# A change to a kernel

A Trainium2 kernel in Tile. Each change is traced through the code before it is run; then its result is given, and at the end why.

## The inputs

From the reference program:

~~~python
D_MODEL = 2048
BATCH = 1
SEQ = 512
DEPTH = 1
DEC_BATCH = 8
DEC_SEQ = 4
PAST_LEN = 2048
PAGE_SIZE = 128
HEAD_DIM = 64
D_CONV = D_MODEL // 2
N_HEADS = (D_MODEL // 2) // HEAD_DIM
D_ATTN = N_HEADS * HEAD_DIM
D_MIX = D_CONV + D_ATTN
CONV_A_WIDTH = 31
DIL_PATTERNS = ((128, 1), (512, 4), (2048, 16))
WIN_MAX = max(w for w, _ in DIL_PATTERNS)
ROPE_THETA = 10000.0
D_FF = 5632
FFN_CONV_WIDTH = 3
EPS = 1e-6
NEG_INF = -1e30
kernel_name = 'hymba_conformer_dilated_convffn_step'
_drawn_inputs = setup_inputs
def setup_inputs(seed: int = 0) -> dict:
    key = jax.random.key(seed)
    ks = jax.random.split(key, 26)
    def nrm(k, shape, s):
        return jax.random.normal(k, shape, jnp.float32) * s
    wb = min(WIN_MAX, PAST_LEN)
    L = DEPTH
    return {
        'x_prompt': nrm(ks[0], (BATCH, SEQ, D_MODEL), 1.0),
        'x_sample': nrm(ks[1], (DEC_BATCH, DEC_SEQ, D_MODEL), 1.0),
        'cache_win_k': nrm(ks[2], (L, DEC_BATCH, wb, N_HEADS, HEAD_DIM), 1.0),
        'cache_win_v': nrm(ks[3], (L, DEC_BATCH, wb, N_HEADS, HEAD_DIM), 1.0),
        'state_conv_a': nrm(ks[4], (L, DEC_BATCH, CONV_A_WIDTH - 1, D_CONV), 0.5),
        'state_ffn_conv': nrm(ks[5], (L, DEC_BATCH, FFN_CONV_WIDTH - 1, 2 * D_FF), 0.5),
        'c_prompt': nrm(ks[6], (BATCH, D_MODEL), 1.0),
        'c_sample': nrm(ks[7], (DEC_BATCH, D_MODEL), 1.0),
        'norm_mix_g': 1.0 + nrm(ks[8], (L, D_MODEL), 0.02),
        'norm_ffn_g': 1.0 + nrm(ks[9], (L, D_MODEL), 0.02),
        'w_ada': nrm(ks[10], (L, D_MODEL, 6 * D_MODEL), 0.5 * D_MODEL ** -0.5),
        'b_ada': nrm(ks[11], (L, 6 * D_MODEL), 0.02),
        'w_in': nrm(ks[12], (L, D_MODEL, 2 * D_CONV + 3 * D_ATTN), D_MODEL ** -0.5),
        'conv_a_w': nrm(ks[13], (L, CONV_A_WIDTH, D_CONV), CONV_A_WIDTH ** -0.5),
        'conv_a_b': nrm(ks[14], (L, D_CONV), 0.02),
        'ln_a_g': 1.0 + nrm(ks[15], (L, D_CONV), 0.02),
        'ln_a_b': nrm(ks[16], (L, D_CONV), 0.02),
        'q_norm_g': 1.0 + nrm(ks[17], (L, HEAD_DIM), 0.02),
        'k_norm_g': 1.0 + nrm(ks[18], (L, HEAD_DIM), 0.02),
        'w_out': nrm(ks[19], (L, D_MIX, D_MODEL), D_MIX ** -0.5),
        'w_up': nrm(ks[20], (L, D_MODEL, 2 * D_FF), D_MODEL ** -0.5),
        'ffn_conv_w': nrm(ks[21], (L, FFN_CONV_WIDTH, 2 * D_FF), FFN_CONV_WIDTH ** -0.5),
        'ffn_conv_b': nrm(ks[22], (L, 2 * D_FF), 0.02),
        'w_down': nrm(ks[23], (L, D_FF, D_MODEL), D_FF ** -0.5),
    }
def setup_inputs(seed=0):
    import zlib
    import numpy as np
    out = dict(_drawn_inputs(seed))
    spreads = {}
    factors = {'norm_mix_g': 2.77,
     'norm_ffn_g': 2.921,
     'conv_a_b': 8.0,
     'ln_a_g': 8.0,
     'ln_a_b': 8.0,
     'q_norm_g': 8.0,
     'k_norm_g': 2.839,
     'ffn_conv_b': 8.0}
    for name, (base, spread) in spreads.items():
        noise = np.random.default_rng([zlib.crc32(name.encode()), seed]).standard_normal(out[name].shape)
        drawn = base * np.exp(spread * noise) if base else spread * noise
        out[name] = __import__('jax').numpy.asarray(drawn.astype(out[name].dtype))
    for name, factor in factors.items():
        out[name] = (out[name] * factor).astype(out[name].dtype)
    return out
~~~

## The kernel

This version passes the check below. Parts that the changes do not touch are left out, as marked.

~~~python
from collections import deque
from contextlib import ExitStack
from functools import partial
from itertools import chain
import numpy as np
import concourse.bass as bass
import concourse.tile as tile
from concourse import mybir
F32 = mybir.dt.float32
F32R = mybir.dt.float32r
AF = mybir.ActivationFunctionType
ALU = mybir.AluOpType
AX = mybir.AxisListType
PSUM = bass.MemoryType.PSUM
P = 128
D = 2048
KT = D // P
SEQ = 512
DB = 8
DT = 4
HALF = 272
HP = 256
HS = 16
N_HEADS = 16
HD = 64
NP = N_HEADS // 2
DC = 1024
CT = DC // P
W_CONV = 31
D_FF = 5632
FT = D_FF // P
UT = 2 * FT
PAST = 2048
EPS = 1e-6
NEG = -1e30
PATTERNS = ((128, 1), (512, 4), (2048, 16))
NOLD = 896
NKEY = NOLD + DB * DT
USEG = 2 + SEQ
UW = USEG + DB * (2 + DT)
UN = UW - 2
CHUNK = 4
NCHUNK = FT // CHUNK
RAW_W = 3
RAW_S = 4
W_BUFS = 5
T_BUFS = 4
QKR = 4
XB = 1
RATE = 2.4
FRATE = 4
TAPS = 3
SIDE2 = 4
PLAN = "h1 a2 h2 a3 h3 a4 h4 a5 h5 a6 a7 h6 m s q7 n v7"
RAW_G = 12
Q = 8
YM = 2
NFIRST = 8
FIRST = ((0, 1), (1, 1), (2, 2), (4, 2), (6, 2), (8, 2), (10, 2), (12, 2), (14, 2))
ADA_STAGES = ([(k, 16 + k, n) for k, n in FIRST] + [(32, 36, 4), (40, 44, 4)] +
              [(48 + k, 64 + k, 4) for k in (0, 4, 8, 12)] + [(80, 84, 4), (88, 92, 4)])
VISITS = ([(f % CHUNK, max(0, f + 1 - CHUNK), min(f + 1, CHUNK)) for f in range(FT)] +
          [(g, FT - CHUNK + g + 1, CHUNK - 1 - g) for g in range(CHUNK - 1)])
D2D = (PAST - DT) * DC // 8
OFF_IDENT, OFF_ONES, OFF_BLK = 0, 128, 256
OFF_HMASK = 384
C_SMALL = 392
C_ROPE = 2 * 2 * HALF
C_PM = 4 * P
C_SM = NKEY
def sample_positions():
    pos = np.arange(PAST)
    keep = (pos >= PAST - 512) | (pos % 16 < DT)
    return pos[keep]
def log_mult(delta):
    m = np.zeros(delta.shape, np.int64)
    for window, dil in PATTERNS:
        m += (delta >= 0) & (delta <= window) & (delta % dil == 0)
    return np.where(m > 0, 8.0 * np.log(np.maximum(m, 1)), NEG).astype(np.float32)
def token_positions():
    s = np.tile(PAST + np.arange(DT), DB // 2)
    return np.concatenate([np.arange(256), s, np.arange(256, 512), s])
def constants():
# ... lines 84 to 93 left out
    rope = np.concatenate([np.tile(cos, (4, 1)), np.tile(np.concatenate([-sin, sin]), (2, 1))], axis=1)
# ... lines 95 to 103 left out
def build(ctx, tc, A):
    nc = tc.nc
    def pool(name, bufs=1, space=None, side=None, to=ctx):
        kw = {"name": name, "bufs": bufs}
        if space is not None:
            kw["space"] = space
        if side is not None:
            kw["side"] = side
        return to.enter_context(tc.tile_pool(**kw))
    pers = pool("pers")
    wp = pool("wp")
    hx = ctx.enter_context(ExitStack())
# ... lines 116 to 120 left out
    def f32(p, shape, name, **kw):
        return p.tile(shape, F32, name=name, **kw)
    def main_ps():
        return ps_main.tile([P, 2, 512], F32, name="acc")
    def halves(t):
        return t[:, :, 0:HALF]
    def pv(t):
        return t[:, :, 0:HP]
    def sv(t):
        return t[:, :, HP:HALF]
    def sv4(t):
        return t[:, :, HP:HALF].rearrange("p c (b t) -> p c b t", t=DT)
    def strided(view, dims):
        return bass.AP(view.tensor, view.offset, [list(view.ap[0])] + dims)
    def per_batch(ap):
        return ap.rearrange("p (c b o) -> p c b o", c=2, o=1).broadcast_to([P, 2, DB // 2, DT])
# ... lines 137 to 155 left out
    modT = f32(pers, [P, 96, 9], "modT")
    SH1, SC1, G1, SH2, SC2, G2 = (16 * i for i in range(6))
    silc = cin
    silu_ins = nc.scalar.activation(silc, cin, AF.Silu).ins
    def raw_tile():
        return rs.tile([P, 1024], F32, name="raw_s", bufs=RAW_S)
    def load_w(src):
        raw = wp.tile([P, 1024], F32, name="raw_w", bufs=RAW_W)
        ins = nc.sync.dma_start(raw, src).ins
        return raw.rearrange("p (u a m) -> p u a m", u=2, m=P), ins
    def split_w(r3):
        hi = wp.tile([P, 4, P], F32R, name="whi", bufs=3)
        lo = wp.tile([P, 4, P], F32R, name="wlo", bufs=3)
        pace[0] = split(hi, lo, r3)
        return hi, lo
    def mm3(out, whi, wlo, xhi, xlo, start, stop):
        prods = ((whi, xhi), (whi, xlo), (wlo, xhi))
        for i, (w, x) in enumerate(prods):
            for c in range(2):
                nc.tensor.matmul(out[:, c, 0:HALF], lhsT=w, rhs=x[:, c, :],
                                 start=start and i == 0, stop=stop and i == 2)
    def mm_unit(out, src, xhi, xlo, k0, start, stop):
        raw, ins = load_w(src)
        for u in range(2):
            hi, lo = split_w(raw[:, u])
            tick(TAPS)
            for a in range(4):
                k = 4 * u + a
                mm3(out, hi[:, a, :], lo[:, a, :], xhi[:, k0 + k], xlo[:, k0 + k],
                    start and k == 0, stop and k == 7)
        return ins
    def mm_pair_unit(outs, src, xhi, xlo, k0, start, stop):
        raw, _ = load_w(src)
        for u in range(2):
            hi, lo = split_w(raw[:, u])
            for a in range(4):
                k = 2 * u + a // 2
                mm3(outs[a % 2], hi[:, a, :], lo[:, a, :], xhi[:, k0 + k], xlo[:, k0 + k],
                    start and k == 0, stop and k == 3)
    def run(*gens):
        for g in gens:
            for _ in g:
                pass
# ... lines 199 to 203 left out
    def tick(n):
        credit[0] = min(credit[0] + n, len(background))
        while credit[0] >= 1:
            credit[0] -= 1
            with tc.issue_after(pace[0]):
                background.popleft()()
    def interleave(main, side, rate):
        due = 0.0
        for n, _ in enumerate(main):
            if n % 2:
                next(pend[0], None)
            due += rate
            while due >= 1.0:
                due -= 1.0
                next(side, None)
    def ada_loads(s, get):
        n = ADA_STAGES[s][2]
        for i in range(KT * n // 4):
            t = get()
            nc.sync.dma_start(t, A[f"w_ada{s}"][i])
            yield t
    def ada_stage(psp, tmp, s, loaded=None, banks=None):
        t_a, t_b, n = ADA_STAGES[s]
        groups, w = min(4, 2 * n), P * max(1, n // 2)
        per = 1024 // (groups * w)
        ps = banks[0] if banks is not None else psp.tile([P, 512], F32, name="x", bufs=XB)
        loaded = loaded or ada_loads(s, raw_tile)
        for i in range(KT // per):
            t = next(loaded)
            for k in range(per):
                kt = per * i + k
                for j in range(groups):
                    c = w * (groups * k + j)
                    nc.tensor.matmul(ps[32 * j:32 * j + 9, 0:w], lhsT=silc[:, kt, :], rhs=t[:, c:c + w],
                                     start=kt == 0, stop=kt == KT - 1)
            yield
        st = tmp.tile([P, 256], F32, name="ast", bufs=1)
        nc.gpsimd.memset(st[:, 0:w], 0.0)
        for j in range(groups):
            copy = nc.scalar.copy if j % 2 else nc.vector.tensor_copy
            copy(st[32 * j:32 * j + 9, 0:w], ps[32 * j:32 * j + 9, 0:w])
        pt = banks[1] if banks is not None else psp.tile([P, 512], F32, name="m")
        ns, nj = w // P, groups // 2
        for q in range(ns):
            nc.tensor.transpose(pt[:, q * P:(q + 1) * P], st[:, q * P:(q + 1) * P], ident)
        pt_v = pt[:, 0:w].rearrange("p (s j x) -> p j s x", s=ns, x=32)
        for u, t0 in enumerate((t_a, t_b)):
            nc.vector.tensor_tensor(
                modT[:, t0:t0 + n, :].rearrange("p (j s) r -> p j s r", j=nj),
                pt_v[:, nj * u:nj * u + nj, :, 0:9],
                b_ada[:, t0:t0 + n].rearrange("p (j s o) -> p j s o", j=nj, o=1).broadcast_to([P, nj, ns, 9]),
                op=ALU.add)
    def scale_fold(base, gains, k0, n):
        m = modT[:, base + k0:base + k0 + n, :]
        nc.vector.scalar_tensor_tensor(
            m, m, 1.0, gains[:, k0:k0 + n].rearrange("p (k o) -> p k o", o=1).broadcast_to([P, n, 9]),
            op0=ALU.add, op1=ALU.mult)
    def wtile(tmp):
        return tmp.tile([P, 2, HALF], F32, name="w", bufs=W_BUFS)
    def newton(dst, r, v, tmp, add, mul):
        a = wtile(tmp)
        nc.vector.scalar_tensor_tensor(a, v, add, r, op0=ALU.add, op1=ALU.mult)
        nc.vector.scalar_tensor_tensor(a, a, mul, r, op0=ALU.mult, op1=ALU.mult)
        nc.vector.scalar_tensor_tensor(dst, a, 1.5, r, op0=ALU.add, op1=ALU.mult)
    def rstd_from(ps, n, tmp, dst):
        r = wtile(tmp)
        nc.scalar.activation(r, halves(ps), AF.Ln, bias=eps_t[:, 0:1], scale=1.0 / n)
        nc.scalar.activation(r, r, AF.Exp, scale=-0.5)
        newton(dst, r, halves(ps), tmp, n * EPS, -0.5 / n)
    def sumsq(acc, src, tmp, first):
        if first:
            nc.scalar.activation(acc, src, AF.Square)
        else:
            sq = wtile(tmp)
            nc.scalar.activation(sq, src, AF.Square)
            nc.vector.tensor_tensor(acc, acc, sq, op=ALU.add)
    def ones_sum(ps, w, src, start=True, stop=True):
        for c in range(2):
            nc.tensor.matmul(ps[:, c, 0:HALF], lhsT=w, rhs=src[:, c, :], start=start, stop=stop)
    def modulated(xk, rstd, sc, sh, hi, lo, xn):
        nc.vector.tensor_tensor(xn, xk, rstd, op=ALU.mult)
        nc.scalar.activation(pv(xn), pv(xn), AF.Identity, bias=modT[:, sh, 0:1], scale=modT[:, sc, 0:1])
        nc.vector.tensor_tensor(sv4(xn), sv4(xn), per_batch(modT[:, sc, 1:9]), op=ALU.mult)
        nc.vector.tensor_tensor(sv4(xn), sv4(xn), per_batch(modT[:, sh, 1:9]), op=ALU.add)
        if hi is None:
            return
        nc.scalar.copy(hi, xn)
        nc.vector.tensor_tensor(lo, xn, hi.bitcast(F32), op=ALU.subtract)
    def gated_add(dst, ps, gate, tmp):
        nc.vector.scalar_tensor_tensor(pv(dst), pv(ps), modT[:, gate, 0:1], pv(dst),
                                       op0=ALU.mult, op1=ALU.add)
        t = tmp.tile([P, 2, HS], F32, name="tg", bufs=2)
        nc.vector.tensor_tensor(t.rearrange("p c (b t) -> p c b t", t=DT), sv4(ps),
                                per_batch(modT[:, gate, 1:9]), op=ALU.mult)
        nc.vector.tensor_tensor(sv(dst), sv(dst), t, op=ALU.add)
    def split(hi, lo, src):
        nc.scalar.copy(hi, src)
        return nc.vector.tensor_tensor(lo, src, hi.bitcast(F32), op=ALU.subtract).ins
    def hl_tiles():
        return (hlp.tile([P, KT, 2, HALF], F32R, name="hhi"), hlp.tile([P, KT, 2, HALF], F32R, name="hlo"))
    def half_tile():
        return halfp.tile([P, 8, 2, HALF], F32, name="half")
    mid = ctx.enter_context(ExitStack())
    psm = pool("psm", bufs=4 - XB, space=PSUM, to=mid)
    with tc.issue_after(silu_ins):
        nc.scalar.preload_act_table_set("natural_log_exp_and_others")
    b1 = mid.enter_context(ExitStack())
    rs = pool("rs", to=b1)
    wk = pool("wk", bufs=4, to=b1)
    w_in = A["w_in"]
    rope = f32(wk, [P, 2, 2, HALF], "rope", bufs=1)
# ... lines 315 to 321 left out
    def qkr_tile():
        return wk.tile([P, 2, HALF], F32, name="qkr", bufs=QKR)
# ... lines 324 to 335 left out
        ins = nc.scalar.activation(sq, xh[k // 8][:, k % 8], AF.Square).ins
# ... lines 337 to 339 left out
    with tc.issue_after(ins):
        nc.scalar.dma_start(rope, A["c_rope"])
        nc.scalar.dma_start(pm, A["c_pm"])
    def first_tile(t, blocks, k0, n):
        ps = main_ps()
        for a, (hi, lo) in enumerate(blocks):
            mm3(ps, hi, lo, xhi_k(k0 + a), xlo_k(k0 + a), a == 0, a == n - 1)
        if k0 == 0:
            nc.scalar.copy(part[:, t], halves(ps))
        else:
            nc.vector.tensor_tensor(part[:, t], halves(ps), part[:, t], op=ALU.add)
    def xhi_k(k):
        return hhi[:, k]
    def xlo_k(k):
        return hlo[:, k]
    def first_tiles(s, k0, n):
        for g in range(n):
            raw, _ = load_w(A[f"w_in0_{s}"][g])
            for u in range(2):
                hi, lo = split_w(raw[:, u])
                for j in range(4 // n):
                    first_tile((8 // n) * g + (4 // n) * u + j,
                               [(hi[:, n * j + a, :], lo[:, n * j + a, :]) for a in range(n)], k0, n)
                yield
# ... lines 364 to 374 left out
    def qk_tile(src, n, dst_new, hp):
# ... lines 376 to 383 left out
        for c in range(2):
            s_ps = psm.tile([P, 512], F32, name="m")
# ... lines 386 to 388 left out
        nc.scalar.activation(r, r, AF.Exp, scale=-0.5)
# ... lines 390 to 400 left out
    def attn_prompt(hp, qr, kr, vt):
        rows = [slice(HD * par, HD * par + HD) for par in range(2)]
        for qi in range(4):
            n = P * (qi + 1)
            shared = qi < 2
            def m_tile():
                return psm.tile([P, 512], F32, name="m")
            def t_tile():
                return wk.tile([P, 512], F32, name="t2k", bufs=T_BUFS)
# ... lines 410 to 421 left out
            for par, s_ps in enumerate(sps):
                p = both[:, 256 * par:256 * par + 256] if shared else t_tile()
                st = wk.tile([P, 3], F32, name="st", bufs=8)
# ... lines 425 to 456 left out
    def project(t):
        if t < 4:
            return part[:, t]
        ps = main_ps()
        mm_unit(ps, w_in[t, 0], hhi, hlo, 0, True, False)
        yield
        mm_unit(ps, w_in[t, 1], hhi, hlo, 8, False, True)
        src = wtile(wk)
        nc.scalar.copy(src, halves(ps))
        yield
        return src
    early = {}
    def q_part(hp):
        src = yield from project(3 * hp)
        early[hp] = qk_tile(src, 0, qs, hp)
    def qk_pair(hp):
        if hp not in early:
            yield from q_part(hp)
        qr = early.pop(hp)
        src = yield from project(3 * hp + 1)
        kr = qk_tile(src, 1, kn, hp)
        nc.scalar.dma_start(A["o_k_p"][hp], pv(kr))
        early[hp] = qr, kr
        heads_qk.add(hp)
    def v_part(hp):
# ... lines 482 to 485 left out
        vt = wk.tile([P, 4, P], F32, name="vt", bufs=1)
        t_ps = psm.tile([P, 512], F32, name="m")
# ... lines 488 to 494 left out
    def qkv(hp):
        return chain(qk_pair(hp), v_part(hp))
    def finish_attention():
        yield from pend[0]
    def ada_rest(stages, psp, tmp):
        for s in stages:
            yield from ada_stage(psp, tmp, s)
    def gate_tile(ps_g):
        sig = wtile(wk)
        sig_ins = nc.scalar.activation(sig, halves(ps_g), AF.Sigmoid).ins
        with tc.issue_after(sig_ins):
            nc.scalar.preload_act_table_set("natural_log_exp_and_others")
        return sig
    def conv_tile(i, ps_v, sig, g_p=None, g_s=None):
        if g_p is None:
            g_p = r2p.tile([P, 30 + SEQ], F32, name="g_p", bufs=2)
            g_s = r2p.tile([P, DB, 30 + DT], F32, name="g_s", bufs=2)
# ... lines 512 to 518 left out
        def win(j):
            return g_p[:, j:j + SEQ].rearrange("p (c n) -> p c n", c=2)
        def tap(j):
            nc.vector.scalar_tensor_tensor(pa, win(j), cw[:, i, j:j + 1], pa, op0=ALU.mult, op1=ALU.add)
        def sample(c):
            pr = wk.tile([P, 4, DT, W_CONV + 1], F32, name="t2k", bufs=T_BUFS)
            win_s = strided(g_s[:, 4 * c:4 * c + 4, :], [[30 + DT, 4], [1, DT], [1, W_CONV]])
            taps = cw[:, i, 0:W_CONV].rearrange("p (a o j) -> p a o j", a=1, o=1).broadcast_to([P, 4, DT, W_CONV])
            nc.vector.tensor_tensor(pr[:, :, :, 0:W_CONV], win_s, taps, op=ALU.mult)
            nc.vector.tensor_reduce(sv4(acc)[:, c], pr[:, :, :, 0:W_CONV], axis=AX.X, op=ALU.add)
            if c:
                nc.vector.tensor_scalar(sv(acc), sv(acc), cw[:, i, W_CONV:W_CONV + 1], None, op0=ALU.add)
                nc.scalar.dma_start(A["o_ca_s"][i], g_s)
        nc.scalar.activation(pa, win(0), AF.Identity, bias=cw[:, i, W_CONV:W_CONV + 1], scale=cw[:, i, 0:1])
        nc.scalar.dma_start(A["o_ca_p"][i], g_p[:, SEQ:])
        background.extend(partial(sample, c) for c in range(2))
        background.extend(partial(tap, j) for j in range(1, W_CONV))
        if i:
            background.append(lambda: nc.gpsimd.tensor_tensor(asum, acc, asum if i > 1 else mixA[:, 0], op=ALU.add))
    def conv_group(i):
        sig = None
        for t in (1, 0):
            ps = main_ps()
            for h in range(2):
                mm_unit(ps, w_in[24 + 2 * i + t, h], hhi, hlo, 8 * h, h == 0, h == 1)
                if h and t:
                    sig = gate_tile(ps)
                elif h:
                    conv_tile(i, ps, sig)
                yield
    hk = NOLD // 2
    def attn_sample(j):
        while not {2 * j, 2 * j + 1} <= heads_qk:
            yield
        qb = r2p.tile([P, DB, 2, 32], F32, name="qb")
# ... lines 554 to 561 left out
        p = r2p.tile([P, NKEY], F32, name="p")
        st = wk.tile([P, 6], F32, name="sst", bufs=2)
        for h in range(2):
            w = hk + 32 * h
            s_ps = psm.tile([P, 512], F32, name="x", bufs=XB)
# ... lines 567 to 587 left out
        nc.scalar.activation(p, p, AF.Exp, bias=st[:, 3:4], scale=0.125, accum_out=st[:, 4:5])
# ... lines 589 to 591 left out
        o_ps = psm.tile([P, 512], F32, name="x", bufs=XB)
        for kt in range(8):
            w = P if kt < 7 else 32
            if kt == 4:
                while not {2 * j, 2 * j + 1} <= heads:
                    yield
                vnew = r2p.tile([DB * DT, 1, 256], F32, name="vnew")
                t_ps = psm.tile([P, 512], F32, name="m")
# ... lines 600 to 602 left out
            if kt % 4 == 0:
                t_ps = psm.tile([P, 512], F32, name="m")
# ... lines 605 to 607 left out
                pT = wk.tile([P, 512], F32, name="t2k", bufs=T_BUFS)
# ... lines 609 to 626 left out
        om = wk.tile([P, 8, HD], F32, name="t2k", bufs=T_BUFS)
        nc.vector.tensor_tensor(om, o_ps.rearrange("p (h d) -> p h d", d=HD),
                                hmask.rearrange("p (h o) -> p h o", o=1).broadcast_to([P, 8, HD]), op=ALU.mult)
        od = wk.tile([P, HD], F32, name="t2k", bufs=T_BUFS)
        nc.vector.tensor_reduce(od, om.rearrange("p h d -> p d h"), axis=AX.X, op=ALU.add)
        t_ps = psm.tile([P, 512], F32, name="m")
        nc.tensor.transpose(t_ps[0:HD, 0:P], od, ident)
        src = t_ps[0:HD, 0:P].rearrange("p (c b n r t) -> p c b n r t", c=2, n=2, r=2, t=DT)
# ... lines 635 to 651 left out
    def stages(a, b):
        return ada_rest(range(len(FIRST) + a, len(FIRST) + b), psm, wk)
    side = chain(stages(0, 2), attn_sample(0), stages(2, 4), attn_sample(1), stages(4, 6), attn_sample(2),
                 stages(6, 7), attn_sample(3))
    ln = {}
    def ln_mean():
        tick(len(background))
        ps = main_ps()
        ones_sum(ps, ones, asum)
        ln["mean"] = wtile(wk)
        nc.scalar.activation(ln["mean"], halves(ps), AF.Copy, scale=-1.0 / DC)
        yield
    def ln_var():
        ps = main_ps()
        for i in range(CT):
            nc.vector.tensor_tensor(mixA[:, i], mixA[:, i], ln["mean"], op=ALU.add)
            sq = wtile(wk)
            nc.scalar.activation(sq, mixA[:, i], AF.Square)
            ones_sum(ps, ones, sq, start=i == 0, stop=i == CT - 1)
        ln["rstd"] = wtile(wk)
        rstd_from(ps, DC, wk, ln["rstd"])
        yield
    def ln_apply():
        for i in range(CT):
            nc.vector.tensor_tensor(mixA[:, i], mixA[:, i], ln["rstd"], op=ALU.mult)
            ins = nc.scalar.activation(mixA[:, i], mixA[:, i], AF.Silu, bias=cw[:, i, W_CONV + 2:W_CONV + 3],
                                       scale=cw[:, i, W_CONV + 1:W_CONV + 2]).ins
        with tc.issue_after(ins):
            nc.scalar.preload_act_table_set("natural_log_exp_and_others")
        yield
# ... lines 682 to 687 left out
    x2 = [half_tile()]
    nc.scalar.dma_start(x2[0], A["xT"][:, 0:8])
    def gated(m, ps, tmp):
        gated_add(x2[m // 8][:, m % 8], ps, G1 + m, tmp)
    def first_pair(h, tmp):
        pss = [main_ps(), main_ps()]
        for q in range(2):
            mm_pair_unit(pss, A["w_out0"][2 * h + q], mhi, mlo, 8 * h + 4 * q, q == 0, q == 1)
            yield
        for j in range(2):
            gated(j, pss[j], tmp)
    def conv_half():
        yield from first_pair(0, wk)
        for m in range(2, 8):
            ps = main_ps()
            mm_unit(ps, A["w_out"][m, 0], mhi, mlo, 0, True, True)
            gated(m, ps, wk)
            yield
    side = chain(finish_attention(), side)
# ... lines 707 to 723 left out
    ssum2 = op.tile([P, 2, HALF], F32, name="ssum", bufs=1)
    def finished(m):
        nc.scalar.dma_start(A["o_y"][m], x2[m // 8][:, m % 8])
    def rest():
        yield from first_pair(1, op)
        for m in range(2):
            finished(m)
            sumsq(ssum2, x2[0][:, m], op, m == 0)
        for m in range(2, KT):
            ps = main_ps()
            for h in range(1 if m < 8 else 0, 2):
                yield mm_unit(ps, A["w_out"][m, h], mhi, mlo, 8 * h, h == 0 or m < 8, h == 1)
            gated(m, ps, op)
            finished(m)
            if m < KT - 1:
                sumsq(ssum2, x2[m // 8][:, m % 8], op, False)
    last_ada = len(FIRST) + 7
    raw_g = deque()
    loads = ada_loads(last_ada, lambda: og.tile([P, 1024], F32, name="raw_g"))
    def loaded():
        while True:
            yield raw_g.popleft()
    ada = ada_stage(psf, op, last_ada, loaded(), [psf.tile([P, 512], F32, name="b") for _ in range(2)])
    for i, ins in enumerate(rest()):
        if ins is not None and i >= 6:
            if i >= 18:
                next(ada)
            with tc.issue_after(ins):
                t = next(loads, None)
            if t is not None:
                raw_g.append(t)
    for _ in range(5):
        next(ada)
    sq = wtile(op)
    nc.scalar.activation(sq, x2[1][:, 7], AF.Square)
    ps = main_ps()
    ones_sum(ps, ones, ssum2, True, False)
    ones_sum(ps, ones, sq, False, True)
    rstd2 = op.tile([P, 2, HALF], F32, name="ssum", bufs=1)
    rstd_from(ps, D, op, rstd2)
    run(ada)
    o2.close()
    hs.close()
    fs = ctx.enter_context(ExitStack())
    hf = pool("hf", to=fs)
    def operand(name, *dims):
        return [hf.tile([P, *dims, Q, HALF], F32R, name=name + n) for n in ("hi", "lo")]
    B1, B2 = operand("b1", 2), operand("b2", 2)
    T1, T2, T3 = operand("t1"), operand("t2"), operand("t3")
    B11, B21, B22, T4 = ([t[:, i] for t in b] for b, i in ((B1, 0), (B2, 0), (B2, 1), (B1, 1)))
    def normalized(h, j, n):
        x = x2[h][:, j:j + n]
        v = x.rearrange("p k c n -> p k (c n)")
        r = rstd2.rearrange("p (o c) n -> p o (c n)", o=1).broadcast_to([P, n, 2 * HALF])
        nc.vector.tensor_tensor(v, v, r, op=ALU.mult)
        k = 8 * h + j
        for c in range(2):
            xs = x[:, :, c, HP:HALF].rearrange("p k (b t) -> p k b t", t=DT)
            for base, alu in ((SC2, ALU.mult), (SH2, ALU.add)):
                m = modT[:, base + k:base + k + n, 1 + 4 * c:5 + 4 * c].rearrange("p k (b o) -> p k b o", o=1)
                nc.vector.tensor_tensor(xs, xs, m.broadcast_to([P, n, DB // 2, DT]), op=alu)
        for i in range(n):
            nc.scalar.activation(pv(x[:, i]), pv(x[:, i]), AF.Identity, bias=modT[:, SH2 + k + i, 0:1],
                                 scale=modT[:, SC2 + k + i, 0:1])
    def blocks(h, j, n):
        src = x2[h][:, j:j + n].rearrange("p k c n -> p c k n")
        hi, lo = (b[:, :, j:j + n] for b in (B1, B2)[h])
        return split(hi, lo, src)
    def combine(j, n):
        b11, b12, b21, b22 = (x2[h][:, j:j + n, c] for h in range(2) for c in range(2))
        nc.vector.tensor_tensor(b11, b12, b11, op=ALU.subtract)
        yield
        split(T1[0][:, j:j + n], T1[1][:, j:j + n], b11)
        yield
        nc.vector.tensor_tensor(b12, b22, b12, op=ALU.subtract)
        yield
        split(T3[0][:, j:j + n], T3[1][:, j:j + n], b12)
        yield
        nc.vector.tensor_tensor(b22, b22, b11, op=ALU.subtract)
        yield
        split(T2[0][:, j:j + n], T2[1][:, j:j + n], b22)
        yield
        nc.vector.tensor_tensor(b21, b21, b22, op=ALU.subtract)
        yield
    copies = [(n, b, i) for n in "kv" for b in range(DB) for i in range(8)]
    def shift_cache(ins, n=1):
        for _ in range(n):
            if copies:
                name, b, i = copies.pop(0)
                with tc.issue_after(ins):
                    nc.sync.dma_start(
                        A[f"o_{name}_s"][b, i * D2D:(i + 1) * D2D].rearrange("(p f) -> p f", p=P),
                        A[f"cache_{name}"][b, DT * DC + i * D2D:DT * DC + (i + 1) * D2D].rearrange("(p f) -> p f", p=P))
    def bank():
        return psf.tile([P, 512], F32, name="b")
    def mm1(out, whi, wlo, xhi, xlo, start, stop):
        for i, (w, x) in enumerate(((whi, xhi), (whi, xlo), (wlo, xhi))):
            nc.tensor.matmul(out[:, 0:HALF], lhsT=w, rhs=x, start=start and i == 0, stop=stop and i == 2,
                             skip_group_check=True)
    def direct(f, outs, before):
        for h in range(2):
            raws = [load_w(A["w_up"][t, h]) for t in (f, FT + f)]
            shift_cache(raws[1][1])
            for u in range(2):
                before(h, u)
                ws = [split_w(raw[:, u]) for raw, _ in raws]
                for a in range(4):
                    k = 4 * u + a
                    for out, (hi, lo) in zip(outs, ws):
                        for c in range(2):
                            mm1(out[c], hi[:, a], lo[:, a], *(b[:, c, k] for b in (B1, B2)[h]),
                                h == 0 and k == 0, h == 1 and k == 7)
    todo = deque((h, j) for h in range(2) for j in range(0, 8, 2))
    for _ in range(2):
        normalized(*todo.popleft(), 2)
    def plain(h, u):
        for j in (4 * u, 4 * u + 2):
            ins = blocks(h, j, 2)
            if todo:
                with tc.issue_after(ins):
                    normalized(*todo.popleft(), 2)
    first = [main_ps(), main_ps()]
    direct(0, [[t[:, c] for c in range(2)] for t in first], plain)
    o1.close()
    fe = pool("fe", to=fs)
    fw = f32(fe, [P, UT, 4], "fw")
    nc.scalar.dma_start(fw, A["ffn_conv"])
    nraw = [0]
    def load_u(src):
        nraw[0] += 1
        if nraw[0] % 5 in (2, 4):
            raw = fe.tile([P, 1024], F32, name="raw_x", bufs=2)
            ins = nc.sync.dma_start(raw, src).ins
            return raw.rearrange("p (u a m) -> p u a m", u=2, m=P), ins
        return load_w(src)
    us = [f32(fe, [P, UW], n, bufs=1) for n in ("usg", "usv")]
    for t in us:
        nc.gpsimd.memset(t[:, 0:2], 0.0)
    def segments(t):
        return t[:, USEG:].rearrange("p (b w) -> p b w", w=2 + DT)
    def open_us(st_in, j):
        for i, t in enumerate(us):
            nc.scalar.copy(segments(t)[:, :, 0:2], st_in[:, 2 * j + i])
    def place(us, c, op, ps, t=None):
        prompt = us[:, 2 + HP * c:2 + HP * (c + 1)]
        sample = us[:, USEG:].rearrange("p (c b w) -> p c b w", c=2, w=2 + DT)[:, c, :, 2:]
        op(prompt, ps[:, 0:HP], t and t[:, 0:HP])
        op(sample, ps[:, HP:HALF].rearrange("p (b t) -> p b t", t=DT),
           t and t[:, HP:HALF].rearrange("p (b t) -> p b t", t=DT))
    def plus(out, ps, t):
        nc.vector.tensor_tensor(out, ps, t, op=ALU.add)
    def copied(out, ps, t):
        nc.scalar.copy(out, ps)
    def state_tile(c):
        st_in = fe.tile([P, 2 * CHUNK, DB, 2], F32, name="st_in", bufs=2)
        nc.scalar.dma_start(st_in, A["state_f"][c])
        return st_in
    def placed(outs, st_in, j):
        open_us(st_in, j)
        for t, out in zip(us, outs):
            for c in range(2):
                place(t, c, copied, out[c])
    st_in = state_tile(0)
    placed([[t[:, c] for c in range(2)] for t in first], st_in, 0)
    second = [[bank(), bank()] for _ in range(2)]
    sums = chain(combine(0, 4), combine(4, 4))
    def while_sums(h, u):
        for _ in range(4):
            next(sums, None)
    direct(1, second, while_sums)
    run(sums)
    for j in (0, 4):
        split(T4[0][:, j:j + 4], T4[1][:, j:j + 4], x2[1][:, j:j + 4, 0])
    hx.close()
    fp = pool("fp", to=fs, side="right")
    def product(out, w, b, start, stop):
        for u in range(2):
            hi, lo = split_w(w[:, u])
            for a in range(4):
                k = 4 * u + a
                mm1(out, hi[:, a], lo[:, a], b[0][:, k], b[1][:, k], start and k == 0, stop and k == 7)
    def part_tile(name, bufs=1):
        return fe.tile([P, HALF], F32, name=name, bufs=bufs)
    def up_weights(f):
        g0, _ = load_u(A["w_up"][f, 0])
        v0, _ = load_u(A["w_up"][FT + f, 0])
        v1, ins = load_u(A["w_up"][FT + f, 1])
        shift_cache(ins)
        s1 = fe.tile([P, 2, 4, P], F32, name="sum", bufs=1)
        nc.vector.tensor_tensor(s1, v0, v1, op=ALU.add)
        nc.vector.tensor_tensor(v0, g0, v0, op=ALU.subtract)
        return g0, v0, v1, s1
    def up_mm(f, b1, b2, b3):
        a11, s3, a22, s1 = weights.pop(f)
        usg, usv = us
        a12, ins = load_u(A["w_up"][f, 1])
        shift_cache(ins)
        product(b1, a11, B11, True, True)
        p1 = part_tile("p1", 2)
        nc.scalar.copy(p1, b1[:, 0:HALF])
        nc.vector.tensor_tensor(a11, s1, a11, op=ALU.subtract)
        product(b2, a12, B21, True, True)
        nc.vector.tensor_tensor(a12, a12, a11, op=ALU.subtract)
        place(usg, 0, plus, b2, p1)
        product(b1, a11, T2, False, True)
        u2 = part_tile("u2")
        nc.scalar.copy(u2, b1[:, 0:HALF])
        product(b3, s1, T1, True, True)
        p5 = fp.tile([P, HALF], F32, name="p5", bufs=1)
        nc.scalar.copy(p5, b3[:, 0:HALF])
        product(b1, s3, T3, False, True)
        u3 = part_tile("u3")
        nc.scalar.copy(u3, b1[:, 0:HALF])
        place(usv, 1, plus, p5, u3)
        product(b3, a12, B22, False, True)
        place(usg, 1, plus, b3, u2)
        product(b1, a22, T4, False, True)
        place(usv, 0, copied, b1)
    def up_conv(m, us, tails, slot):
        nc.gpsimd.tensor_copy(tails[:, slot, 0, :], us[:, SEQ:SEQ + 2])
        nc.gpsimd.tensor_copy(tails[:, slot, 1:9, :], segments(us)[:, :, DT:DT + 2])
        acc = fp.tile([P, UN], F32, name="ca", bufs=2)
        nc.scalar.activation(acc, us[:, 0:UN], AF.Identity, bias=fw[:, m, 3:4], scale=fw[:, m, 0:1])
        for j in (1, 2):
            nc.vector.scalar_tensor_tensor(acc, us[:, j:j + UN], fw[:, m, j:j + 1], acc, op0=ALU.mult, op1=ALU.add)
        return acc
    acts = {}
    def gated_act(f):
        j = f % CHUNK
        gt = up_conv(f, us[0], tails[0], 2 * j)
        vl = up_conv(FT + f, us[1], tails[0], 2 * j + 1)
        nc.scalar.activation(gt, gt, AF.Silu)
        a = fp.tile([P, 2, HALF], F32, name="a", bufs=1)
        nc.vector.tensor_tensor(pv(a), gt[:, 0:SEQ].rearrange("p (c n) -> p c n", c=2),
                                vl[:, 0:SEQ].rearrange("p (c n) -> p c n", c=2), op=ALU.mult)
        def smp(t):
            return strided(t[:, USEG:UN], [[24, 2], [6, 4], [1, DT]])
        nc.vector.tensor_tensor(sv4(a), smp(gt), smp(vl), op=ALU.mult)
        hi = fp.tile([P, 2, HALF], F32R, name="ahi", bufs=5)
        lo = fp.tile([P, 2, HALF], F32R, name="alo", bufs=5)
        split(hi, lo, a)
        acts[f] = (hi, lo)
    def down(v, between=lambda: None):
        g, k0, n = VISITS[v]
        for q in range(2):
            raw, ins = load_u(A["w_down"][v, q])
            if q:
                shift_cache(ins)
            for j in range(2):
                m = 4 * g + 2 * q + j
                hi, lo = split_w(raw[:, j])
                ps = main_ps()
                for k in range(n):
                    ahi, alo = acts[k0 + k]
                    mm3(ps, hi[:, k, :], lo[:, k, :], ahi, alo, k == 0, k == n - 1)
                ym = fp.tile([P, 2, HALF], F32, name="ym", bufs=YM)
                nc.scalar.activation(pv(ym), pv(ps), AF.Copy, scale=modT[:, G2 + m, 0:1])
                nc.vector.tensor_tensor(sv4(ym), sv4(ps), per_batch(modT[:, G2 + m, 1:9]), op=ALU.mult)
                nc.gpsimd.dma_start(A["o_y"][m], ym, accum_op=ALU.add)
            if not q:
                between()
    weights = {2: up_weights(2)}
    tails = [None]
    def tails_tile():
        tails[0] = fe.tile([P, 2 * CHUNK, 9, 2], F32, name="tails", bufs=2)
    tails_tile()
    gated_act(0)
    placed(second, st_in, 1)
    gated_act(1)
    for f in range(2, FT):
        if f % CHUNK == 0:
            st_in = state_tile(f // CHUNK)
            tails_tile()
        open_us(st_in, f % CHUNK)
        if f == 2:
            t, t3 = main_ps(), main_ps()
            up_mm(f, t[:, 0], t[:, 1], t3[:, 0])
        else:
            up_mm(f, bank(), bank(), bank())
        gated_act(f)
        if f % CHUNK == CHUNK - 1:
            nc.scalar.dma_start(A["o_fc"][f // CHUNK], tails[0])
        if f == 2:
            down(0)
        def ahead():
            if f + 1 < FT:
                weights[f + 1] = up_weights(f + 1)
        down(f - 1, ahead)
    for v in range(FT - 1, len(VISITS)):
        down(v)
    assert not copies
def tok(xp, xs):
    s = xs.reshape(DB * DT, -1)
    return np.concatenate([xp[0:256], s[0:16], xp[256:512], s[16:32]], axis=0)
def untok(y):
    p = np.concatenate([y[0:256], y[272:528]], axis=0)
    s = np.concatenate([y[256:272], y[528:544]], axis=0)
    return p, s
def chan(a, n):
    return np.asarray(a).reshape(n, P).T
def kernel(**inputs):
    import concourse.bacc as _bacc
    from concourse.bass_utils import run_bass_kernel_spmd as _run
    I = {k: np.asarray(v) for k, v in inputs.items()}
    small, rope, pm, sm = constants()
    def units(w, tiles):
        a = w.reshape(2, 8, P, -1, P)
        a = a.transpose(3, 0, 2, 1, 4)
        return np.ascontiguousarray(a[tiles].reshape(len(tiles), 2, P, 8 * P))
# ... lines 1033 to 1041 left out
    qk_g = np.stack([np.tile(np.roll(g, s), 2) for s in (0, HD // 2) for g in (I["q_norm_g"][0], I["k_norm_g"][0])],
                    axis=1)
    def pair_units(w, pairs):
        a = w.reshape(4, 4, P, -1, P)[:, :, :, pairs]
        return np.ascontiguousarray(a.transpose(3, 0, 2, 1, 4, 5).reshape(len(pairs), 4, P, 8 * P))
# ... lines 1047 to 1059 left out
    w_up = units(I["w_up"][0], np.arange(UT))
# ... lines 1061 to 1085 left out
    outs = {
        "o_y": (KT, P, 2, HALF), "o_k_p": (NP, P, 2, HP), "o_v_p": (NP, P, 2, HP),
        "o_k_n": (P, NP, 2, HS), "o_v_n": (P, NP, 2, HS),
        "o_ca_p": (CT, P, 30), "o_ca_s": (CT, P, DB, 30 + DT),
        "o_fc": (NCHUNK, P, 2 * CHUNK, 9, 2),
        "o_k_s": (DB, (PAST - DT) * DC), "o_v_s": (DB, (PAST - DT) * DC),
    }
    nc = _bacc.Bacc("TRN2", target_bir_lowering=False, num_devices=1)
    aps = {k: nc.dram_tensor(k, a.shape, mybir.dt.from_np(a.dtype), kind="ExternalInput").ap()
           for k, a in arrays.items()}
    for k, s in outs.items():
        aps[k] = nc.dram_tensor(k, s, F32, kind="ExternalOutput").ap()
# ... lines 1098 to 1100 left out
    R = {k: np.asarray(r[k]) for k in outs}
    yp, ys = untok(R["o_y"].reshape(D, 2 * HALF).T)
    def heads(a):
        return np.ascontiguousarray(a.reshape(DC, SEQ).T.reshape(1, 1, SEQ, N_HEADS, HD))
    def new_rows(a):
        return a.reshape(2, HD, NP, DB, DT).transpose(3, 4, 2, 0, 1).reshape(DB, DT, N_HEADS, HD)
    def window(old, new):
        return np.concatenate([old.reshape(DB, PAST - DT, N_HEADS, HD), new_rows(new)], axis=1)[None]
# ... lines 1109 to 1119 left out
~~~

## The check

Each version is built for the chip and then run in the instruction-level simulator with its race detector on. The run must end, and the outputs must be finite and agree with the reference within bounds. A version can fail by a data race, a semaphore race, a deadlock, NaN or inf, wrong values, a read of memory that it has not written, or a refusal by the build. The simulator fills memory that was never written with NaN and refuses most reads of bytes that still belong to an earlier tile. Tile gives a tile its slot at its first write; tiles of one tag take their slots in the order in which the code first writes them, while other ready work may be reordered; a deadlock over slots is found when the kernel is built.

## Change 1, to the kernel above

~~~diff
--- before.py
+++ after.py
@@ -54,7 +54,8 @@
 PLAN = "h1 a2 h2 a3 h3 a4 h4 a5 h5 a6 a7 h6 m s q7 n v7"
 RAW_G = 12
 Q = 8
-YM = 2
+YM = 3
+PLAIN = 3
 NFIRST = 8
 FIRST = ((0, 1), (1, 1), (2, 2), (4, 2), (6, 2), (8, 2), (10, 2), (12, 2), (14, 2))
 ADA_STAGES = ([(k, 16 + k, n) for k, n in FIRST] + [(32, 36, 4), (40, 44, 4)] +
@@ -296,9 +297,12 @@
         nc.vector.tensor_tensor(t.rearrange("p c (b t) -> p c b t", t=DT), sv4(ps),
                                 per_batch(modT[:, gate, 1:9]), op=ALU.mult)
         nc.vector.tensor_tensor(sv(dst), sv(dst), t, op=ALU.add)
+    pinned = [False]
+    def pin(ins):
+        return tc.keep_in_program_order(ins) if pinned[0] else ins
     def split(hi, lo, src):
-        nc.scalar.copy(hi, src)
-        return nc.vector.tensor_tensor(lo, src, hi.bitcast(F32), op=ALU.subtract).ins
+        pin(nc.scalar.copy(hi, src))
+        return pin(nc.vector.tensor_tensor(lo, src, hi.bitcast(F32), op=ALU.subtract)).ins
     def hl_tiles():
         return (hlp.tile([P, KT, 2, HALF], F32R, name="hhi"), hlp.tile([P, KT, 2, HALF], F32R, name="hlo"))
     def half_tile():
@@ -746,18 +750,18 @@
     ada = ada_stage(psf, op, last_ada, loaded(), [psf.tile([P, 512], F32, name="b") for _ in range(2)])
     for i, ins in enumerate(rest()):
         if ins is not None and i >= 6:
-            if i >= 18:
+            if i >= 20:
                 next(ada)
             with tc.issue_after(ins):
                 t = next(loads, None)
             if t is not None:
                 raw_g.append(t)
-    for _ in range(5):
-        next(ada)
     sq = wtile(op)
     nc.scalar.activation(sq, x2[1][:, 7], AF.Square)
     ps = main_ps()
     ones_sum(ps, ones, ssum2, True, False)
+    for _ in range(2):
+        next(ada)
     ones_sum(ps, ones, sq, False, True)
     rstd2 = op.tile([P, 2, HALF], F32, name="ssum", bufs=1)
     rstd_from(ps, D, op, rstd2)
@@ -771,39 +775,42 @@
     B1, B2 = operand("b1", 2), operand("b2", 2)
     T1, T2, T3 = operand("t1"), operand("t2"), operand("t3")
     B11, B21, B22, T4 = ([t[:, i] for t in b] for b, i in ((B1, 0), (B2, 0), (B2, 1), (B1, 1)))
-    def normalized(h, j, n):
+    def normalized(h, j, n, eng):
         x = x2[h][:, j:j + n]
         v = x.rearrange("p k c n -> p k (c n)")
         r = rstd2.rearrange("p (o c) n -> p o (c n)", o=1).broadcast_to([P, n, 2 * HALF])
-        nc.vector.tensor_tensor(v, v, r, op=ALU.mult)
+        pin(nc.vector.tensor_tensor(v, v, r, op=ALU.mult))
         k = 8 * h + j
         for c in range(2):
             xs = x[:, :, c, HP:HALF].rearrange("p k (b t) -> p k b t", t=DT)
             for base, alu in ((SC2, ALU.mult), (SH2, ALU.add)):
                 m = modT[:, base + k:base + k + n, 1 + 4 * c:5 + 4 * c].rearrange("p k (b o) -> p k b o", o=1)
-                nc.vector.tensor_tensor(xs, xs, m.broadcast_to([P, n, DB // 2, DT]), op=alu)
-        for i in range(n):
-            nc.scalar.activation(pv(x[:, i]), pv(x[:, i]), AF.Identity, bias=modT[:, SH2 + k + i, 0:1],
-                                 scale=modT[:, SC2 + k + i, 0:1])
+                pin(eng.tensor_tensor(xs, xs, m.broadcast_to([P, n, DB // 2, DT]), op=alu))
+    def shifted(h, j, n):
+        for i in range(j, j + n):
+            k = 8 * h + i
+            x = x2[h][:, i]
+            pin(nc.scalar.activation(pv(x), pv(x), AF.Identity, bias=modT[:, SH2 + k, 0:1],
+                                     scale=modT[:, SC2 + k, 0:1]))
     def blocks(h, j, n):
         src = x2[h][:, j:j + n].rearrange("p k c n -> p c k n")
         hi, lo = (b[:, :, j:j + n] for b in (B1, B2)[h])
-        return split(hi, lo, src)
+        split(hi, lo, src)
     def combine(j, n):
         b11, b12, b21, b22 = (x2[h][:, j:j + n, c] for h in range(2) for c in range(2))
-        nc.vector.tensor_tensor(b11, b12, b11, op=ALU.subtract)
+        pin(nc.vector.tensor_tensor(b11, b12, b11, op=ALU.subtract))
         yield
         split(T1[0][:, j:j + n], T1[1][:, j:j + n], b11)
         yield
-        nc.vector.tensor_tensor(b12, b22, b12, op=ALU.subtract)
+        pin(nc.vector.tensor_tensor(b12, b22, b12, op=ALU.subtract))
         yield
         split(T3[0][:, j:j + n], T3[1][:, j:j + n], b12)
         yield
-        nc.vector.tensor_tensor(b22, b22, b11, op=ALU.subtract)
+        pin(nc.vector.tensor_tensor(b22, b22, b11, op=ALU.subtract))
         yield
         split(T2[0][:, j:j + n], T2[1][:, j:j + n], b22)
         yield
-        nc.vector.tensor_tensor(b21, b21, b22, op=ALU.subtract)
+        pin(nc.vector.tensor_tensor(b21, b21, b22, op=ALU.subtract))
         yield
     copies = [(n, b, i) for n in "kv" for b in range(DB) for i in range(8)]
     def shift_cache(ins, n=1):
@@ -820,30 +827,38 @@
         for i, (w, x) in enumerate(((whi, xhi), (whi, xlo), (wlo, xhi))):
             nc.tensor.matmul(out[:, 0:HALF], lhsT=w, rhs=x, start=start and i == 0, stop=stop and i == 2,
                              skip_group_check=True)
-    def direct(f, outs, before):
+    def direct(f, outs, load, step):
         for h in range(2):
-            raws = [load_w(A["w_up"][t, h]) for t in (f, FT + f)]
+            raws = [load(A["w_up"][t, h]) for t in (f, FT + f)]
             shift_cache(raws[1][1])
             for u in range(2):
-                before(h, u)
-                ws = [split_w(raw[:, u]) for raw, _ in raws]
-                for a in range(4):
-                    k = 4 * u + a
-                    for out, (hi, lo) in zip(outs, ws):
-                        for c in range(2):
-                            mm1(out[c], hi[:, a], lo[:, a], *(b[:, c, k] for b in (B1, B2)[h]),
-                                h == 0 and k == 0, h == 1 and k == 7)
-    todo = deque((h, j) for h in range(2) for j in range(0, 8, 2))
-    for _ in range(2):
-        normalized(*todo.popleft(), 2)
-    def plain(h, u):
-        for j in (4 * u, 4 * u + 2):
-            ins = blocks(h, j, 2)
-            if todo:
-                with tc.issue_after(ins):
-                    normalized(*todo.popleft(), 2)
-    first = [main_ps(), main_ps()]
-    direct(0, [[t[:, c] for c in range(2)] for t in first], plain)
+                for i, (raw, _) in enumerate(raws):
+                    hi, lo = split_w(raw[:, u])
+                    step(h, u, i)
+                    for a in range(4):
+                        k = 4 * u + a
+                        bhi, blo = (b[:, :, k] for b in (B1, B2)[h])
+                        for q, (w, x) in enumerate(((hi, bhi), (hi, blo), (lo, bhi))):
+                            for c in range(2):
+                                nc.tensor.matmul(outs[i][c][:, 0:HALF], lhsT=w[:, a], rhs=x[:, c],
+                                                 start=h == 0 and k == 0 and q == 0, stop=h == 1 and k == 7 and q == 2,
+                                                 skip_group_check=True)
+    def halves_of(ts):
+        return [[t[:, c] for c in range(2)] for t in ts]
+    todo = [(h, j, 2) for h in range(2) for j in range(0, 8, 2)]
+    pinned[0] = True
+    normalized(*todo[0], nc.vector)
+    shifted(*todo[0])
+    normalized(*todo[1], nc.gpsimd)
+    def plain(h, u, i):
+        n = 4 * h + 2 * u + i
+        blocks(*todo[n])
+        if n < 7:
+            shifted(*todo[n + 1])
+        if n < 6:
+            normalized(*todo[n + 2], nc.gpsimd)
+    outs = [halves_of([main_ps(), main_ps()])]
+    direct(0, outs[0], load_w, plain)
     o1.close()
     fe = pool("fe", to=fs)
     fw = f32(fe, [P, UT, 4], "fw")
@@ -857,6 +872,7 @@
             return raw.rearrange("p (u a m) -> p u a m", u=2, m=P), ins
         return load_w(src)
     us = [f32(fe, [P, UW], n, bufs=1) for n in ("usg", "usv")]
+    fp = None
     for t in us:
         nc.gpsimd.memset(t[:, 0:2], 0.0)
     def segments(t):
@@ -883,19 +899,6 @@
         for t, out in zip(us, outs):
             for c in range(2):
                 place(t, c, copied, out[c])
-    st_in = state_tile(0)
-    placed([[t[:, c] for c in range(2)] for t in first], st_in, 0)
-    second = [[bank(), bank()] for _ in range(2)]
-    sums = chain(combine(0, 4), combine(4, 4))
-    def while_sums(h, u):
-        for _ in range(4):
-            next(sums, None)
-    direct(1, second, while_sums)
-    run(sums)
-    for j in (0, 4):
-        split(T4[0][:, j:j + 4], T4[1][:, j:j + 4], x2[1][:, j:j + 4, 0])
-    hx.close()
-    fp = pool("fp", to=fs, side="right")
     def product(out, w, b, start, stop):
         for u in range(2):
             hi, lo = split_w(w[:, u])
@@ -909,7 +912,7 @@
         v0, _ = load_u(A["w_up"][FT + f, 0])
         v1, ins = load_u(A["w_up"][FT + f, 1])
         shift_cache(ins)
-        s1 = fe.tile([P, 2, 4, P], F32, name="sum", bufs=1)
+        s1 = fe.tile([P, 1024], F32, name="sum", bufs=1).rearrange("p (u a m) -> p u a m", u=2, m=P)
         nc.vector.tensor_tensor(s1, v0, v1, op=ALU.add)
         nc.vector.tensor_tensor(v0, g0, v0, op=ALU.subtract)
         return g0, v0, v1, s1
@@ -919,7 +922,7 @@
         a12, ins = load_u(A["w_up"][f, 1])
         shift_cache(ins)
         product(b1, a11, B11, True, True)
-        p1 = part_tile("p1", 2)
+        p1 = part_tile("p1")
         nc.scalar.copy(p1, b1[:, 0:HALF])
         nc.vector.tensor_tensor(a11, s1, a11, op=ALU.subtract)
         product(b2, a12, B21, True, True)
@@ -963,6 +966,7 @@
         lo = fp.tile([P, 2, HALF], F32R, name="alo", bufs=5)
         split(hi, lo, a)
         acts[f] = (hi, lo)
+    spare, nym = [], [0]
     def down(v, between=lambda: None):
         g, k0, n = VISITS[v]
         for q in range(2):
@@ -976,40 +980,70 @@
                 for k in range(n):
                     ahi, alo = acts[k0 + k]
                     mm3(ps, hi[:, k, :], lo[:, k, :], ahi, alo, k == 0, k == n - 1)
-                ym = fp.tile([P, 2, HALF], F32, name="ym", bufs=YM)
+                nym[0] += 1
+                if spare and nym[0] % 2:
+                    ym = spare[nym[0] // 2 % len(spare)]
+                else:
+                    ym = fp.tile([P, 2, HALF], F32, name="ym", bufs=YM)
                 nc.scalar.activation(pv(ym), pv(ps), AF.Copy, scale=modT[:, G2 + m, 0:1])
                 nc.vector.tensor_tensor(sv4(ym), sv4(ps), per_batch(modT[:, G2 + m, 1:9]), op=ALU.mult)
                 nc.gpsimd.dma_start(A["o_y"][m], ym, accum_op=ALU.add)
             if not q:
                 between()
-    weights = {2: up_weights(2)}
-    tails = [None]
+    st_in = state_tile(0)
+    tails, weights = [None], {}
     def tails_tile():
         tails[0] = fe.tile([P, 2 * CHUNK, 9, 2], F32, name="tails", bufs=2)
     tails_tile()
-    gated_act(0)
-    placed(second, st_in, 1)
-    gated_act(1)
-    for f in range(2, FT):
+    placed(outs[0], st_in, 0)
+    sums = chain(combine(0, 4), combine(4, 4))
+    def while_sums(h, u, i):
+        next(sums, None)
+    outs.append([[bank(), bank()] for _ in range(2)])
+    direct(1, outs[1], load_u, while_sums)
+    def last_sums(h, u, i):
+        nonlocal fp
+        if h == 0:
+            next(sums, None)
+            if i:
+                next(sums, None)
+        elif u == 0:
+            j = 4 * i
+            split(T4[0][:, j:j + 4], T4[1][:, j:j + 4], x2[1][:, j:j + 4, 0])
+            if i:
+                hx.close()
+                fp = pool("fp", to=fs, side="right")
+                pinned[0] = False
+        elif i == 0:
+            gated_act(0)
+        else:
+            weights[PLAIN] = up_weights(PLAIN)
+    outs.append(halves_of([main_ps(), main_ps()]))
+    direct(2, outs[2], load_u, last_sums)
+    for f in range(1, PLAIN):
+        placed(outs[f], st_in, f)
+        gated_act(f)
+    for f in range(PLAIN, FT):
         if f % CHUNK == 0:
             st_in = state_tile(f // CHUNK)
             tails_tile()
         open_us(st_in, f % CHUNK)
-        if f == 2:
-            t, t3 = main_ps(), main_ps()
-            up_mm(f, t[:, 0], t[:, 1], t3[:, 0])
-        else:
-            up_mm(f, bank(), bank(), bank())
+        up_mm(f, bank(), bank(), bank())
         gated_act(f)
         if f % CHUNK == CHUNK - 1:
             nc.scalar.dma_start(A["o_fc"][f // CHUNK], tails[0])
-        if f == 2:
-            down(0)
+        for v in {3: (0, 1), 4: (2,)}.get(f, ()):
+            down(v)
         def ahead():
             if f + 1 < FT:
                 weights[f + 1] = up_weights(f + 1)
-        down(f - 1, ahead)
-    for v in range(FT - 1, len(VISITS)):
+        if f == PLAIN:
+            ahead()
+        else:
+            down(f - 1, ahead)
+    spare.extend(t[:, 0:2 * HALF].rearrange("p (c n) -> p c n", c=2) for t in us)
+    spare.append(fe.tile([P, 1024], F32, name="sum", bufs=1)[:, 0:2 * HALF].rearrange("p (c n) -> p c n", c=2))
+    for v in reversed(range(FT - 1, len(VISITS))):
         down(v)
     assert not copies
 def tok(xp, xs):
~~~

### Trace

1. The hunks in order.
 - Constants: `YM = 3`, new `PLAIN = 3`.
 - `split` gains `pin`, which calls `tc.keep_in_program_order` while `pinned[0]` is set.
 - Last ada stage: `next(ada)` starts at i = 20 instead of 18, and two calls sit between the two `ones_sum` calls (tag `raw_g`, two `b` banks).
 - `normalized` takes an engine. `shifted` is split off. `blocks` no longer returns an instruction.
 - `direct` calls `step(h, u, i)` once per weight tile i (B1, B2, PSUM outs). `plain` handles one entry of `todo` per call.
 - `fp = None`; the old direct(1) block is removed.
 - `sum` is a [P, 1024] tile and `p1` has one buffer.
 - `down` may take its `ym` from `spare`.
 - Three plain up tiles with `while_sums` and `last_sums`; the main loop starts at 3; down visits are rescheduled and the last four reversed; `spare` is filled from `us` and `sum`.

2. `pin` and `split`. `pin` returns either `ins` or the builder's return value, and `.ins` is taken from it. The operations keep their engines and operands. The extra ordering is program order on an engine, and that cannot oppose a data dependency traced in the same order. Nothing is lost here.

3. Ada timing. `rest()` yields 2 + 6 + 16 = 24 times, i = 0..23. Stage (88, 92, 4) has groups = 4, w = 256, per = 1, so it makes 16 loads. Loads begin at i = 6, so i = 17 issues the twelfth and i = 18 the thirteenth. The first consuming `next(ada)` is now at i = 20. Does the thirteenth load then wait for ever, if `raw_g` has 12 slots? It waits for the matmuls on the first `raw_g` tile. Those depend on that tile, `silc` and the bank, not on load 13, and other ready work may be reordered ahead. No cycle is visible, though the pool line of `og` is left out. Loads end at i = 21, so `raw_g` holds 16 entries less those consumed. The calls number 4 + 2 = 6, and `run(ada)` does the remainder. Count agrees.

4. `normalized` on `nc.gpsimd`. The operands are `x2` and `modT`, both SBUF, so the Trainium skill's rule in "GPSIMD Engine Reference" that this engine has no PSUM access is kept. `shifted` follows on ScalarE over the prompt columns only, after the VectorE multiply. Each (h, j) pair is normalized before its `blocks`: todo[0] and todo[1] before the call, and todo[n + 2] in step n for n < 6, which reaches todo[7]. `shifted` covers todo[0], then n + 1 up to 7. All eight entries are prepared before their splits.

5. `direct(0, ..., plain)`, first trip: h = 0, u = 0, i = 0. `split_w(raw[:, u])` is followed by `step(h, u, i)`, where `n = 4 * h + 2 * u + i` = 0 and `blocks(*todo[0])` = `blocks(0, 0, 2)`. That writes `b[:, :, j:j + n]` = B1[:, :, 0:2], hi and lo. Nothing else has written B1: `operand("b1", 2)` created it just before.

6. Then, still for i = 0, `for a in range(4)` with `k = 4 * u + a` gives k = 0, 1, 2, 3, and `bhi, blo = (b[:, :, k] for b in (B1, B2)[h])`. Who writes B1[:, :, 2] before the matmul with a = 2? `todo[1]` = (0, 2, 2) is split only in step n = 1, at i = 1, which is traced after all matmuls of i = 0. The removed `plain(h, u)` ran `for j in (4 * u, 4 * u + 2)` before any matmul of that u. The new one does one pair only.

7. Could the order of instructions rescue it? Dependencies follow the traced order. The matmul on k = 2 precedes the write of k = 2, so the write is ordered after that read. `pinned[0]` cannot move a read after a later write either. So the gate matmuls at k = 2, 3 read `hi` and `lo` bytes of B1 that hold nothing of this tile.

8. Does the fault repeat? Middle trip: h = 0, u = 1, i = 0 has n = 2, `blocks(0, 4, 2)`, reads k = 4..7, so 6 and 7 are missing. h = 1, u = 0, i = 0 has n = 4, `blocks(1, 0, 2)` writes B2[0:2] and reads 0..3. Last: u = 1, i = 0 has n = 6, writes 4, 5 and reads 4..7. For i = 1 all four are present. Four times, two of four k blocks are unwritten, on every schedule.

9. `sums`: `combine` yields 7 times, two of them give 14. `while_sums` advances 8, `last_sums` at h = 0 advances 4 + 2 = 6, total 14. The last subtraction precedes the fourteenth yield, so all statements run. T4 is B1[:, 1], overwritten at h = 1, u = 0, after direct(2) has traced its B1 reads. `hx.close()` comes after the last x2 read. These close.

10. PSUM: the outs of f = 0 are placed before direct(2) takes its `main_ps` pair. The four `bank()` tiles are placed at f = 1 before `up_mm(3)` asks for three. `us` is reused after `gated_act(0)` has traced its reads, and Tile orders the later writes.

11. Weight slots: loads 1..8 serve direct(1) and direct(2), and 9, 10, 11 serve `up_weights(3)`, with 2, 4, 7, 9, 12 in `raw_x`. At `up_mm(3)` two `raw_x` tiles (9, 12) and two `raw_w` tiles (10, 11) are held, within 2 and 3.

12. Down: at f = 3 visits 0 and 1 read acts 0..1. At f = 4 visits 2 and 3 read acts 0..3, with five `ahi` buffers holding 0..4. The loop then covers 3..42, and the reversed tail 46, 45, 44, 43 reads acts 40..43, all alive. `spare` views are 544 columns of tiles 562 and 1024 wide, rewritten only after their last readers. `ym` adds 2176 B and `p1` returns 1088 B, a net 1088 B. No fault.

13. Weighing. The possible slot wait of step 3 shows no cycle, and the space growth is small. The certain fault is steps 5 to 8: TensorE reads B1 blocks 2 and 3 before anything writes them. The expected first failure is a read of memory never written, or still belonging to the pools closed before `hf`. If NaN were merely carried through, it would surface later from the same read.

Verdict before the run: it reads memory that it has not written, or goes out of bounds (chance of passing: 3 in 100).

### Result

The version read memory that it had not written, or went out of bounds.

~~~text
RuntimeError: Attempt to read data for sbuf tensor b1hi_11751 (id: 1329) accessed memory that's potentially conflicting with
  - kn_100 (line 123, 
~~~

## Trying a fix

Steps 5 to 8 found this fault. The refused tensor `b1hi_11751` is the hi half of B1, read by TensorE before its second pair is split; its bytes still conflict with `kn_100`, and the message is cut after "line 123,". Splitting one pair ahead cures all four places.

~~~diff
--- before.py
+++ after.py
@@ -852,6 +852,7 @@
     normalized(*todo[1], nc.gpsimd)
     def plain(h, u, i):
-        n = 4 * h + 2 * u + i
-        blocks(*todo[n])
+        n = 4 * h + 2 * u + i + 1
+        if n < 8:
+            blocks(*todo[n])
         if n < 7:
             shifted(*todo[n + 1])
@@ -859,4 +860,5 @@
             normalized(*todo[n + 2], nc.gpsimd)
     outs = [halves_of([main_ps(), main_ps()])]
+    plain(0, 0, -1)
     direct(0, outs[0], load_w, plain)
     o1.close()
~~~

The call `plain(0, 0, -1)` splits `todo[0]`, and step i = 0 of each u then splits the second pair before the first matmul: entries 1, 3, 5 and 7 at n = 1, 3, 5, 7. Step n = 8 does nothing. Each entry is still normalized and shifted before its split. No tile or slot is added. The remaining risk is a fault behind the early stop, in the rescheduled down visits or `spare`; steps 9 to 12 count against it. Chance of passing: 82 in 100.

The patched version passed the check.

The pass confirms that all four first-tile reads now follow their splits; the patched version was not run on a chip. The patch cures the fault. It keeps one pair per call of `plain` and moves every split, with the shift and normalization beside it, one step earlier, so `todo[0]` is split before the first `split_w` and the last step does nothing. Another place to mend is `direct`, which could call both steps of a u before either tile's matmuls. No run tested the other hunks alone.

## Why change 1 failed

The rule comes from the check's text: a version can fail by a read of memory that it has not written, and most reads of bytes that still belong to an earlier tile are refused. A dependency follows the traced order, so a read traced before its first write has no writer to wait for. Before the change, `plain(h, u)` split both pairs ahead of every matmul of that u.

A chip would be harmed too (not run). By the code, nothing fills blocks 2, 3, 6 and 7 of either h before the gate tile of f = 0 reads them, so 8 of its 16 k products would use leftover bytes.

The trace in hindsight. The verdict before the run was right. Step 6 decided it, by asking who writes B1[:, :, 2] before a = 2. Steps 7 and 8 carried it through the dependency order and the other trips. The recount agrees: 24 yields, 16 loads, 14 advances of `sums`, loads 9 to 12 for `up_mm(3)`, and visits 3..42 then 46..43.

Step 2 rested on a guess about what `tc.keep_in_program_order` returns. Step 3 rested on the left-out `og` pool line. The patched version keeps both places, so its pass settles those two doubts for the check. Step 13 left open whether the read would be refused or NaN would surface later. The message settles that: the read itself was refused.

To carry over. When a preparation callback moves from once per group to once per item inside the group, list the blocks that each item reads, the first item's above all, and check that each is written in the traced order before the read that uses it, not merely by the end of the group.
